# A change to a kernel

A Trainium2 kernel in raw Bass. Each change is traced through the code before it is run; then its result is given, and at the end why.

## The inputs

From the reference program:

~~~python
D_MODEL = 2048
BATCH = 1
SEQ = 256
DEPTH = 1
CHUNK = 64
N_META = 16
Q_BLOCK = 128
EPS = 1e-6
D_SSM = D_MODEL // 2
SSM_GROUP = 16
N_SSM_GROUPS = D_SSM // SSM_GROUP
SSM_STATE = 64
DT_MIN = 1e-3
DT_MAX = 1e-1
MLA_HEADS = 8
QK_NOPE = 128
QK_ROPE = 64
V_HEAD = 128
Q_LORA = 512
KV_LORA = 256
D_ATTN = MLA_HEADS * V_HEAD
ROPE_BASE = 10000.0
D_MIX = D_SSM + D_ATTN
D_IN = D_SSM + Q_LORA + KV_LORA + QK_ROPE
D_FF = 5504
CONV_W = 3
_first_inputs = first_inputs
_narrow_inputs = first_inputs
DEPTH_2 = 2
HEAD_DIM = 128
N_MIXERS = 4
HEADS_PER_MIXER = D_MODEL // HEAD_DIM // N_MIXERS
GROUP_WIDTH = HEADS_PER_MIXER * HEAD_DIM
MIX_WIDTH = N_MIXERS * GROUP_WIDTH
ROPE_THETA = 500000.0
ROPE_FRACTION = 4
NSA_KV_WIDTH = HEAD_DIM
NSA_CMP_BLOCK = 32
NSA_CMP_STRIDE = 16
NSA_CMP_HIDDEN = 256
NSA_SLC_BLOCK = 64
NSA_TOPK = 16
NSA_LOCAL_BLOCKS = 2
NSA_WINDOW = 512
DIFF_QK_DIM = HEAD_DIM // 2
D_FF_2 = 5632
CONV_WIDTH = 3
NEG_INF = -1e30
FORCE_SCORE = 1e9
def setup_inputs(seed=0):
    out = dict(first_inputs(seed))
    for name, value in second_inputs(seed + 1).items():
        if name != "x":
            out[name + "_2"] = value
    return out
def setup_inputs(seed=0):
    import zlib
    import numpy as np
    out = dict(_drawn_inputs(seed))
    spreads = {}
    factors = {'lam_re': 3.229,
     'norm_mix_pre_2': 8.0,
     'norm_mix_post_2': 8.0,
     'norm_mlp_pre_2': 8.0,
     'norm_mlp_post_2': 8.0,
     'nsa_pe_k_2': 8.0,
     'nsa_pe_v_2': 8.0,
     'nsa_cmp_k1_2': 8.0,
     'nsa_cmp_k2_2': 8.0,
     'nsa_cmp_v1_2': 8.0,
     'nsa_cmp_v2_2': 7.11,
     'fox_forget_bias_2': 8.0,
     'diff_lambda_2': 8.0,
     'diff_norm_2': 64.0,
     'mlp_conv_b_2': 28.234}
    for name, (base, spread) in spreads.items():
        noise = np.random.default_rng([zlib.crc32(name.encode()), seed]).standard_normal(out[name].shape)
        drawn = base * np.exp(spread * noise) if base else spread * noise
        out[name] = jnp.asarray(drawn.astype(out[name].dtype))
    for name, factor in factors.items():
        out[name] = (out[name] * factor).astype(out[name].dtype)
    return out
~~~

## The kernel

This version passes the check below. Parts that the changes do not touch are left out, as marked.

~~~python
import math
from contextlib import ExitStack
import concourse.bass as bass
import numpy as np
from concourse import mybir
F32 = mybir.dt.float32
F32R = mybir.dt.float32r
ALU = mybir.AluOpType
ACT = mybir.ActivationFunctionType
P = 128
D = 2048
DC = D // P
# ... lines 13 to 17 left out
T1 = META + SEQ
# ... lines 19 to 22 left out
SCALE1 = 1.0 / math.sqrt(192)
QT1 = ((0, 80), (80, 128), (208, 64))
# ... lines 25 to 31 stand in the diff
T2 = SEQ
FF2 = 5632
# ... lines 34 to 41 left out
TOKW = 272
# ... lines 43 to 47 left out
        at = [slots + h for h in range(halves)]
# ... lines 49 to 84 left out
    at = 0
# ... lines 86 to 94 left out
def front_plan():
    uses, banks = {}, 0
    for name, count, each in (("in", 15, 1), ("sums", 1, 1), ("q_b", 1, 4), ("sums", 1, 1), ("q_b", 2, 4), ("k_b", 1, 8), ("rstd_t", 1, 1),
                              ("rope", 1, 5), ("v_b", 1, 6)):
        first = sum(1 for n, _ in uses if n == name)
# ... lines 100 to 104 left out
TK = T1 - META + 2
# ... lines 106 to 112 left out
    at = 0
# ... lines 114 to 175 left out
    def at(self, name, shape, offset, dtype=F32):
        self.serial += 1
        return self.nc.alloc_sbuf_tensor_at(f"{name}_{self.serial}", shape, dtype, offset=self.base + offset)
R_RAW = 0
R_WHI = R_RAW + RAW * TILE * 4
R_X = R_WHI + RAW * TILE * 4
CH = T1 * 4
R_XN = R_X + 16 * CH
R_F = R_XN + 32 * CH
R_Y = R_F + 32 * CH
R_C = R_Y + 16 * CH
R_C_SIZE = NC2 * 4 + 64
R_V = R_C + (R_C_SIZE + 31) // 32 * 32
R_S = R_V + (max(NV1, NV2) * 4 + 31) // 32 * 32
R_END = 212864
def build(nc, ins, outs, dbg=None, upto=None):
    ctx = ExitStack()
    with ctx:
        b = Builder(nc, ctx)
        assert R_S + 24000 < R_END, (R_S, R_END)
        sem = lambda n: ctx.enter_context(nc.semaphore(n))
# ... lines 197 to 208 left out
        A = [ctx.enter_context(nc.psum_tensor(f"att{s}", [P, 512], F32)) for s in range(4)]
        stream = ins["stream"]
        class Phase:
# ... lines 212 to 218 left out
            def sem(self, name):
                s = nc.alloc_semaphore(f"{self.name}_{name}")
                self.sems.append(s)
                return s
# ... lines 223 to 233 left out
        xT = b.at("xT", [P, DC, T1], R_X)
# ... lines 235 to 239 left out
        u1 = b.at("u", [P, 16, T1], R_Y)
        cur = {"c": c1, "map": C1}
        def cst(name, n):
            at = cur["map"][name]
            return c0[:, at:at + n] if at < HEAD else cur["c"][:, at - HEAD:at - HEAD + n]
# ... lines 245 to 251 stand in the diff
        kvl = b.at("kv_lo", [P, 2, T1], R_XN + 10 * CH, F32R)
        qn = b.at("q_nope", [P, 8, T1], R_XN + 12 * CH)
        qp = b.at("q_pe", [P, 4, T1], R_XN + 20 * CH)
        kn = b.at("k_nope", [P, 8, T1], R_XN + 24 * CH)
        by_cos_ = b.at("rope_a", [P, 2, T1], R_XN)
        by_sin_ = b.at("rope_b", [P, 2, T1], R_XN + 2 * CH)
# ... lines 258 to 264 stand in the diff
        tc_ = b.at("c_products", [P, 2, 4, 4, 16], R_S + 2048)
        lat = b.at("latent", [P, 7, T1], R_S + 4096)
        kr = b.at("k_rope", [P, T1], R_S + 12288)
        R_W = R_S + 12288 + CH
# ... lines 269 to 272 left out
        R_W2 = R_W + 5 * CH + 64 * (J1 + 1)
        rstd0 = b.at("rstd_in", [P, T1], R_W2)
        rstd_q = b.at("rstd_qa", [P, T1], R_W2 + CH)
        sql = b.at("sq_latent", [P, 2, T1], R_W2 + 2 * CH)
# ... lines 277 to 284 stand in the diff
        tz = b.at("taps", [P, 2, 4, P], R_F + 16384)
        ub = [b.at("u_block", [P, BLK], at) for at in (R_F + 20480, R_W2 + 4 * CH)]
        vt = b.at("u_steps", [P, 8, 4, 16], R_F + 20480 + CH)
        vp = b.at("y_steps", [P, 4, P], R_F + 22528 + CH)
# ... lines 289 to 301 left out
        NA = len(ANGLES)
        s5raw = b.at("s5_raw", [P, 96], R_Q)
        sm = b.at("s5_small", [P, 8, PAIRS], R_Q + 384)
        pt_ = b.at("power_tmp", [P, 4, PAIRS, 3], R_Q + 384 + 1024)
# ... lines 306 to 328 stand in the diff
        U = len(units)
        with Phase("front") as ph:
            (s5_in, v_in, c_in, c_rest, s5_rest, eps_set, dt_done, decay, mag_done, angles_done, sines, step, powers, early_to,
             early_part, zeroed, late_to, late_part, d_in, x_paired, c_neg, dec_done, c_part, c_done, bparted, x_done) = (ph.sem(k) for k in (
# ... lines 333 to 335 left out
            (x_high, x_low, x_squared, x_summed, rooted, inverted, l_squared, l_added, l_summed, l_high, l_low, made, by_cos,
             swapped, by_sin) = (ph.sem(k) for k in (
                 "x_high", "x_low", "x_squared", "x_summed", "rooted", "inverted", "l_squared", "l_added", "l_summed", "l_high",
                 "l_low", "made", "by_cos", "swapped", "by_sin"))
            (b_part, b_done, e_made, e_kept, b_turned, b_kept, shifted, t_done, v_turned, v_kept, ub_turned, ub_kept, fed, parts,
# ... lines 341 to 348 stand in the diff
            gain = lambda name, c: v1[:, V1[name] + c:V1[name] + c + 1]
            ident = lambda k: cst("ident", 128)[0:k, 0:k]
# ... lines 351 to 353 left out
            def _(sp):
# ... lines 355 to 377 left out
                sp.wait_ge(x_summed, 8)
# ... lines 379 to 385 left out
                sp.dma_start(xT[:, :, :], ins["hT"].rearrange("p (c t) -> p c t", c=DC)).then_inc(reloaded, 16)
                sp.wait_ge(reloaded, 16)
            @ph.block.gpsimd
            def _(pool):
# ... lines 390 to 402 stand in the diff
                    else:
                        pool.wait_ge(mag_done, 4)
                    pool.tensor_scalar(dec[:, :, 1:J1], mags[:, 3, pair(c)].unsqueeze(2).to_broadcast([P, 4, J1 - 1]), 1.0, None,
                                       ALU.mult).then_inc(dec_done, 1)
                def c_powers(c):
# ... lines 408 to 416 left out
                    for part, (x, y, op) in enumerate(((pr, pi, ALU.add), (pi, pr, ALU.subtract))):
# ... lines 418 to 423 left out
                        pool.wait_ge(c_part, 2 * c + part + 1)
# ... lines 425 to 429 left out
                        pool.wait_ge(c_done, 2 * c + part + 1)
                def back(c):
                    cos, sin = tab[:, 0, pair(c), :], tab[:, 1, pair(c), :]
# ... lines 433 to 440 left out
                    pool.tensor_tensor(xs[:, c % 2, 0, :, 1:J1 + 1], back_[:, 0, :, :], back_[:, 1, :, :], ALU.subtract)
# ... lines 442 to 454 stand in the diff
                            x = lat[:, 0, :] if i == 0 else qp[:, i - 1, :]
# ... lines 456 to 458 left out
                            pool.tensor_tensor(by_cos_[:, i % 2, :], x, cst("cos", T1), ALU.mult).then_inc(by_cos, 1)
# ... lines 460 to 464 left out
            def _(pe):
# ... lines 466 to 469 left out
                def in_step(n, c):
                    at = slice(c * P, c * P + P)
                    return step3(bank(USE0["in", n])[:, 0:T1], whi[:, slot(n), at], wlo[:, slot(n), at], xh[:, c, :], xl[:, c, :],
# ... lines 473 to 479 stand in the diff
                    if c >= 2:
# ... lines 481 to 549 left out
                def side(n):
                    c, odd = divmod(n - S0, 2)
                    if odd:
                        if 0 <= c < 8:
                            turn_v(c)
                        if 0 <= c - 1 < 8:
                            readout(c - 1)
                        if 0 <= c < 8:
                            feed(c)
                    else:
                        if 0 <= c - 2 < 8:
                            turn_y(c - 2)
                        if 0 <= c < 8:
                            taps(c)
                            turn_b(c)
                            shift(c)
                            turn_u(c)
# ... lines 567 to 580 stand in the diff
                    pe.wait_ge(w_lo, n + 1)
                    if USE0["in", n] >= 4:
# ... lines 583 to 586 left out
                    if n == 14:
# ... lines 588 to 590 left out
                        pe.matmul(bank(use)[:, 0:T1], cst("ones", 128), sql[:, 0, :], start=True, stop=True).then_inc(l_summed, 1)
# ... lines 592 to 651 left out
                def scores(u):
# ... lines 653 to 657 left out
                    if u >= 2:
                        pe.wait_ge(masked, u - 1)
                    pe.matmul(A[u % 2][0:nq, 0:nk], qn[:, h, q0:q0 + nq], kn[:, h, 0:nk], start=True, stop=False, skip_group_check=True)
                    pe.matmul(A[u % 2][0:nq, 0:nk], qp[rows, h // 2, q0:q0 + nq], kr[rows, 0:nk], start=False, stop=True,
                              skip_group_check=True).then_inc(scored, 1)
                def turn_p(u):
                    h, i = units[u]
                    nq = QT1[i][1]
# ... lines 666 to 677 stand in the diff
                    nq = QT1[i][1]
                    pe.wait_ge(copied, u + 1)
                    if u == 0:
                        pe.wait_ge(bank_free, UB)
                    if u >= 2:
                        pe.wait_ge(taken, u - 1)
# ... lines 684 to 686 left out
                    m.then_inc(valued, 1)
# ... lines 688 to 698 left out
            def _(act):
# ... lines 700 to 743 left out
                def side(n):
                    c, odd = divmod(n - S0, 2)
                    if odd:
                        if 0 <= c < 8:
                            keep_ub(c)
                        if 0 <= c - 1 < 8:
                            keep_vp(c - 1)
                    else:
                        if 0 <= c - 2 < 6:
                            finish(c - 2)
                        if 0 <= c < 8:
                            keep_b(c)
                            keep_t(c)
                            keep_v(c)
# ... lines 758 to 766 left out
                for c in range(DC):
# ... lines 768 to 783 stand in the diff
                for n in range(NB):
# ... lines 785 to 787 left out
                    if 1 <= i < 5:
# ... lines 789 to 791 left out
                        act.activation(sql[:, min(i, 2) - 1, :], lat[:, i, :], ACT.Square).then_inc(l_squared, 1)
                    if n == 14:
# ... lines 794 to 798 left out
                        for e in range(2):
                            act.activation(sql[:, e, :], lat[:, 5 + e, :], ACT.Square).then_inc(l_squared, 1)
# ... lines 801 to 807 left out
                def weigh(u):
                    h, i = units[u]
                    nq, nk = QT1[i][1], KEYS1[i]
                    act.wait_ge(maxed, u + 1)
# ... lines 812 to 815 left out
                def copy_turned(u):
                    h, i = units[u]
                    nq = QT1[i][1]
# ... lines 819 to 833 left out
            def _(dve):
# ... lines 835 to 839 left out
                def lo(n):
                    wide = TILE if n < NB else PLAN1[n - NB][2]
                    dve.wait_ge(w_hi, n + 1)
                    dve.tensor_tensor(wlo[:, slot(n), 0:wide], raw[:, slot(n), 0:wide], whi[:, slot(n), 0:wide].bitcast(F32),
                                      ALU.subtract).then_inc(w_lo, 1)
# ... lines 845 to 865 left out
                def factors():
                    dve.wait_ge(sines, 1)
                    dve.wait_ge(mag_done, 4)
                    for a in range(2):
                        m = dve.tensor_tensor(pwc[:, a, :, :], mags[:, :, :].rearrange("p k q -> p q k"),
                                              trig[:, a, 0:4, :].rearrange("p k q -> p q k"), ALU.mult)
                    m.then_inc(powers, 1)
                    dve.wait_ge(powers, 1)
                    dve.tensor_tensor(DEN, lr_, lr_, ALU.mult)
                    link(dve.tensor_tensor(T_A, li_, li_, ALU.mult))
                    dve.tensor_scalar(T_B, pwc[:, 0, :, 0], -1.0, None, ALU.add)
                    link(dve.tensor_tensor(DEN, DEN, T_A, ALU.add))
                    link(dve.reciprocal(DEN, DEN))
                    dve.tensor_tensor(FR, T_B, lr_, ALU.mult)
                    link(dve.tensor_tensor(T_A, pwc[:, 1, :, 0], li_, ALU.mult))
                    link(dve.tensor_tensor(FR, FR, T_A, ALU.add))
                    dve.tensor_tensor(FI, pwc[:, 1, :, 0], lr_, ALU.mult)
                    link(dve.tensor_tensor(T_A, T_B, li_, ALU.mult))
                    link(dve.tensor_tensor(FI, FI, T_A, ALU.subtract))
                    dve.tensor_tensor(pwb[:, 0, :, 0], FR, DEN, ALU.mult).then_inc(powers, 1)
                    dve.tensor_tensor(pwb[:, 1, :, 0], FI, DEN, ALU.mult).then_inc(powers, 1)
                    dve.wait_ge(powers, 3)
                    f = lambda a: pwb[:, a, :, 0:1].to_broadcast([P, PAIRS, 3])
                    for k, (x, y) in enumerate(((0, 0), (1, 1), (0, 1), (1, 0))):
                        m = dve.tensor_tensor(pt_[:, k, :, :], pwc[:, y, :, 0:3], f(x), ALU.mult)
                    m.then_inc(powers, 1)
                    dve.wait_ge(powers, 4)
                    dve.tensor_tensor(pwb[:, 0, :, 1:4], pt_[:, 0, :, :], pt_[:, 1, :, :], ALU.subtract).then_inc(powers, 1)
                    dve.tensor_tensor(pwb[:, 1, :, 1:4], pt_[:, 2, :, :], pt_[:, 3, :, :], ALU.add).then_inc(powers, 1)
                def b_powers(c):
                    wide = lambda f: f.unsqueeze(3).to_broadcast([P, 4, 4, 16])
                    over = lambda f: f.unsqueeze(2).to_broadcast([P, 4, 4, 16])
                    br, bi = over(braw[:, 0, pair(c), :]), over(braw[:, 1, pair(c), :])
                    pr, pi = wide(pwb[:, 0, pair(c), :]), wide(pwb[:, 1, pair(c), :])
                    if c == 0:
                        dve.wait_ge(s5_rest, 32)
                        dve.wait_ge(zeroed, 4)
                        dve.wait_ge(powers, 6)
                    else:
                        dve.wait_ge(b_turned, 2 * c)
                        dve.wait_ge(e_made, c)
                    for part, (x, y, op) in enumerate(((br, bi, ALU.subtract), (bi, br, ALU.add))):
                        dve.tensor_tensor(tb_[:, 0, :, :, :], x, pr, ALU.mult)
                        dve.tensor_tensor(tb_[:, 1, :, :, :], y, pi, ALU.mult).then_inc(b_part, 1)
                        dve.wait_ge(b_part, 2 * c + part + 1)
                        for g in range(2):
                            m = dve.tensor_tensor(wpre[half(g), part, :, half(g)],
                                                  tb_[half(g), 0, :, :, :].rearrange("p q k c -> p q (k c)"),
                                                  tb_[half(g), 1, :, :, :].rearrange("p q k c -> p q (k c)"), op)
                        m.then_inc(b_done, 1)
                        dve.wait_ge(b_done, 2 * c + part + 1)
                def keep_taps(c):
                    dve.wait_ge(e_made, c + 1)
                    if c == 0:
                        dve.wait_ge(d_in, 16)
                    else:
                        dve.wait_ge(shifted, c)
                    dve.tensor_tensor(taps_[:, :], A[2][:, 0:64], dm[:, 64 * c:64 * c + 64], ALU.add).then_inc(e_kept, 1)
                def states(c):
                    flat = lambda x: x.rearrange("p q j -> p (q j)")
                    cos, sin = flat(tab[:, 0, pair(c), :]), flat(tab[:, 1, pair(c), :])
                    fr, fi = A[0][:, 0:BLK], A[1][:, 0:BLK]
                    dve.wait_ge(fed, c + 1)
# ... lines 929 to 935 stand in the diff
                    dve.wait_ge(parts, c + 1)
# ... lines 937 to 949 left out
                def side(n):
                    c, odd = divmod(n - S0, 2)
                    if odd:
                        if 0 <= c < 8:
                            states(c)
                    else:
                        if 0 <= c < 8:
                            keep_taps(c)
                        if 0 <= c < 7:
                            b_powers(c + 1)
                        if c - 2 in (6, 7):
                            copy_y(c - 2)
# ... lines 962 to 977 left out
                for c in range(DC):
                    dve.wait_ge(x_high, c + 1)
# ... lines 980 to 987 stand in the diff
                    if n >= 1:
                        lo(n + 2)
                    dve.wait_ge(w_used, n + 1)
                    if n == 0:
# ... lines 992 to 1008 stand in the diff
                        invert(rstd_q[:, :], 2)
# ... lines 1010 to 1024 left out
                    side(15 + i)
                for j in range(8):
                    dve.wait_ge(made, 13 + j)
                    dve.tensor_tensor(kn[:, j, :], bank(USE0["k_b", 0] + j)[:, 0:T1], rstd0[:, :], ALU.mult).then_inc(bank_free, 1)
# ... lines 1029 to 1034 stand in the diff
                    dve.wait_ge(by_cos, i + 1)
                    dve.tensor_tensor(kr[:, :] if i == 0 else qp[:, i - 1, :], by_cos_[:, i % 2, :], by_sin_[:, i % 2, :],
# ... lines 1037 to 1043 stand in the diff
                        dve.wait_ge(c_done, 16)
# ... lines 1045 to 1052 stand in the diff
                    dve.wait_ge(scored, u + 1)
                    if u >= 2:
                        dve.wait_ge(expd, u - 1)
                    dve.tensor_tensor_reduce(Sm[0:nq, u % 2, 0:nk], A[u % 2][0:nq, 0:nk], cst(("mask0", "mask1", "zero")[i], nk)[0:nq],
                                             1.0, -3e38, ALU.add, ALU.max, st[0:nq, 0, u % 4:u % 4 + 1]).then_inc(masked, 1)
# ... lines 1058 to 1071 stand in the diff
                    dve.wait_ge(valued, u + 1)
                    if u == 0:
                        dve.wait_ge(x_done, 8)
                    dve.tensor_copy(u1[:, 8 + h, q0:q0 + nq], G[u % 2][:, 0:nq]).then_inc(taken, 1)
                for s in range(U + 4):
                    if s < U:
                        mask(s)
                    if 1 <= s < U + 1:
# ... lines 1080 to 1085 stand in the diff
        R_XT, R_FT = R_XN + 2 * DC * T2 * 4, R_F + 2 * DC * T2 * 4
        by_token = b.at("by_token", [P, 4], R_XT + 992)
# ... lines 1088 to 1110 left out
        keep = slice(T1 - TK, T1)
        tail = slice(META, T1)
        last = len(PASSES1) - 1
        with Phase("back") as ph:
# ... lines 1115 to 1146 left out
            def _(pe):
# ... lines 1148 to 1171 left out
                def sum_x(c):
                    pe.wait_ge(x_squared, c + 1)
                    pe.matmul(A[2][:, 0:TK], cst("ones", 128), sq1[:, c % 4, :], start=(c == 0), stop=(c == DC - 1)).then_inc(x_summed, 1)
# ... lines 1175 to 1355 left out
            def _(dve):
                def lo(n):
                    dve.wait_ge(w_hi, n + 1)
                    dve.tensor_tensor(wlo[:, slot(n), 0:wide_of(n)], raw[:, slot(n), 0:wide_of(n)],
                                      whi[:, slot(n), 0:wide_of(n)].bitcast(F32), ALU.subtract).then_inc(w_lo, 1)
# ... lines 1361 to 1478 left out
        cur.update(c=c2, map=C2)
# ... lines 1480 to 1486 left out
        R_B = R_S + 12288
# ... lines 1488 to 1501 left out
        v4c = b.at("v4_c", [P, 2, 512], R_B + 8192)
        rope_a = b.at("rope_a2", [P, 2, T2], R_B)
        rope_b = b.at("rope_b2", [P, 2, T2], R_B + 2048)
        hidh = b.at("cmp_hidden_hi", [P, 4, 128], R_B + 4096, F32R)
# ... lines 1506 to 1512 stand in the diff
        BW = 512 + 7 * CMPW
        tbh = b.at("blocks_hi", [P, 2, BW], R_F + 4096, F32R)
        kvc = b.at("kv_compress", [P, 2, T1], R_F + 4096 + 4992)
# ... lines 1516 to 1539 left out
        def half_units():
            causal = lambda i: cst("causal", 256)[:, (1 - i) * P:256]
            key_tiles = lambda i: [(0, P), (P, P)][:i + 1]
            units = []
            for h in range(4):
                for i in range(2):
                    nk = (i + 1) * P
                    for j in range(2):
                        half = slice(64 * j, 64 * j + 64)
                        units.append(dict(scores=[(q4d[half, h, i * P:(i + 1) * P], k4d[half, h, 0:nk], 0)], nk=nk,
# ... lines 1550 to 1552 left out
                                          first=(j == 0), last=(j == 1)))
            for h in range(4):
                for i in range(2):
                    q = slice(i * P, (i + 1) * P)
                    nk = (i + 1) * P
# ... lines 1558 to 1560 left out
                    for j in range(2):
                        units.append(dict(scores=[(qr[:, h, q], kvs[:, j, 0:nk], 0)], nk=nk, mask=causal(i), keys=key_tiles(i),
                                          values=[tok[:, k, j * P:(j + 1) * P] for k in range(i + 1)],
                                          factor=gates[:, i, 3 * h + 1 + j:3 * h + 2 + j], mixer=0, h=h, i=i,
                                          first=False, last=(j == 1)))
            for h in range(4):
                for i in range(2):
                    nk = (i + 1) * P
# ... lines 1569 to 1580 left out
        def layer(l):
            units = half_units()
# ... lines 1583 to 1599 left out
            n0 = N1 + l * N2
            u0 = U1 + l * USES2
# ... lines 1602 to 1614 stand in the diff
                     "x_low", "x_squared", "x_summed", "r_turned", "u_copied", "u_scaled", "ident", "conv", "acted", "hid_done",
                     "f_high", "f_low", "d_half", "halved", "v_loaded", "gathered", "spread"))
# ... lines 1617 to 1654 left out
                def _(pe):
# ... lines 1656 to 1663 left out
                    def sum_x(c, e):
                        pe.wait_ge(x_squared, DC * e + c + 1)
                        pe.matmul(A[1][:, 0:T2], cst("ones", 128), sq_x[:, c % 8, :], start=(c == 0), stop=(c == DC - 1)).then_inc(x_summed, 1)
# ... lines 1667 to 1711 left out
                    def scores(u):
# ... lines 1713 to 1721 left out
                        if u >= 2:
                            pe.wait_ge(masked, u - 1)
                        for j, (left, right, c0) in enumerate(x["scores"]):
                            m = pe.matmul(A[u % 2][:, c0:c0 + right.shape[-1]], left, right, start=(j == 0),
                                          stop=(j == len(x["scores"]) - 1), skip_group_check=True)
# ... lines 1727 to 1737 stand in the diff
                        pe.wait_ge(copied, u + 1)
                        if x["first"] and x["group"] >= 1:
                            pe.wait_ge(taken, x["group"])
                        for j, (k0, kn) in enumerate(x["keys"]):
                            m = pe.matmul(A[3][:, 0:P], x["values"][j], PT[0:kn, u % 2, j * P:(j + 1) * P],
                                          start=(x["first"] and j == 0), stop=(x["last"] and j == len(x["keys"]) - 1))
                        m.then_inc(valued, 1)
# ... lines 1745 to 1771 left out
                    def side(z):
                        if z is None:
                            return
                        if z < 6:
                            turn_rope(z)
                        if z == 8:
                            pe.wait_ge(lm, 1)
                            pe.matmul(A[2][:, 0:2], cst("ones", 128), lamb[:, 0:2], start=True, stop=True).then_inc(lm, 1)
                        if Z_ROPE <= z < Z_ROPE + 8:
                            turn_rope(z - Z_ROPE + 6)
                        s = z - Z_UNIT
                        if 0 <= s < U:
                            scores(s)
                        if 2 <= s < U + 2:
                            turn(s - 2)
                        if 3 <= s < U + 3:
                            value(s - 3)
                        n = z - Z_NORM
                        if 1 <= n < 5:
                            pe.wait_ge(squared, n)
                            if n >= 3:
                                pe.wait_ge(d_rooted, n - 2)
                            pe.matmul(A[n % 2][:, 0:T2], cst("ones", 128), sqd[:, n - 1, :], start=True, stop=True).then_inc(rms_sum, 1)
                        q, odd = divmod(z - Z_STICK, 2)
                        if odd and 0 <= q < 6:
                            stick(q)
# ... lines 1798 to 1804 left out
                    for n, (kind, k, wide, mid, end) in enumerate(PLAN2):
# ... lines 1806 to 1824 left out
                        elif kind in ("at", "bv", "cv", "dv"):
                            cols, per, nk = (TOKW, 7, (7, 7, 2)[k]) if kind == "at" else (512, 4, 4)
# ... lines 1827 to 1876 left out
                        elif kind == "w2":
                            if k == 0:
                                pe.wait_ge(z_low, 4)
                            for e in range(4):
                                pe.wait_ge(bank_free, u0 + use + e - 3)
                                for j in range(4):
                                    lo = (4 * e + j) * P
# ... lines 1884 to 1934 left out
                def _(act):
# ... lines 1936 to 1942 left out
                    def weigh(u):
                        x = units[u]
                        nk = x["nk"]
# ... lines 1946 to 1950 left out
                    def copy_turned(u):
# ... lines 1952 to 1955 left out
                        kn = x["keys"][0][1]
# ... lines 1957 to 1987 left out
                    def side(z):
# ... lines 1989 to 2103 left out
                def _(dve):
                    def lo(n):
                        if n0 + n >= n_all:
                            return
                        wide = wide_of(n)
                        dve.wait_ge(w_hi, n0 + n + 1)
                        dve.tensor_tensor(wlo[:, slot(n), 0:wide], raw[:, slot(n), 0:wide],
                                          whi[:, slot(n), 0:wide].bitcast(F32), ALU.subtract).then_inc(w_lo, 1)
# ... lines 2112 to 2155 left out
                    def mask(u):
                        x = units[u]
                        nk = x["nk"]
                        dve.wait_ge(scored, u + 1)
                        if u >= 2:
                            dve.wait_ge(expd, u - 1)
                        dve.tensor_tensor_reduce(Sm[:, u % 2, 0:nk], A[u % 2][:, 0:nk], x["mask"], -1.0, 3e38, ALU.add, ALU.min,
                                                 st[:, 0, u % 4:u % 4 + 1]).then_inc(masked, 1)
                    def weigh(u):
                        x = units[u]
                        r = st[:, 3, u % 4:u % 4 + 1]
                        dve.wait_ge(expd, u + 1)
                        dve.reciprocal(r, st[:, 2, u % 4:u % 4 + 1]).then_inc(inv, 1)
                        if x["factor"] is not None:
                            if u == first_of[0]:
                                dve.wait_ge(gated, 1)
                            if u < first_of[0]:
                                dve.wait_ge(lm, 5)
# ... lines 2174 to 2184 stand in the diff
                        if x["last"] and x["mixer"] != 3:
                            count += 1
                            hi_of[i] = count
                    def take(u):
# ... lines 2189 to 2192 left out
                        if x["mixer"] == 3:
                            dve.wait_ge(valued, u + 1)
                            dve.tensor_copy(od[:, x["h"], q], A[3][:, 0:P]).then_inc(taken, 1)
                            return
                        dve.wait_ge(taken_hi, hi_of[u])
                        at = (slice(None), 4 * x["mixer"] + x["h"], q)
                        dve.tensor_tensor(fl2[at], A[3][:, 0:P], fh2[at].bitcast(F32), ALU.subtract).then_inc(taken, 1)
# ... lines 2200 to 2222 left out
                    def side(z):
# ... lines 2224 to 2475 left out
def _cols(w, first, count, width=P, nk=DC):
# ... lines 2477 to 2489 left out
def lay_out(x):
    first, second = [], []
# ... lines 2492 to 2562 left out
    last = np.zeros_like(vec2[0])
# ... lines 2564 to 2577 left out
    cos, sin = np.ones((P, len(positions)), np.float32), np.zeros((P, len(positions)), np.float32)
# ... lines 2579 to 2586 left out
    eye, ones = np.eye(P, dtype=f), np.ones((P, P), f)
    pos = np.arange(T1)
    chunk = np.where(pos < META, 0, 1 + (pos - META) // 64)
    inv = (f(1.0) / (f(10000.0) ** (np.arange(0, ROPE1, 2, dtype=f) / f(ROPE1)))).astype(f)
    cos, sin = _tables(pos, inv, 64)
    masks = []
    for (q0, nq), nk in list(zip(QT1, KEYS1))[:2]:
# ... lines 2594 to 2603 left out
        inv = (f(500000.0) ** (-np.arange(0, rot, 2, dtype=f) / f(rot))).astype(f)
# ... lines 2605 to 2635 left out
~~~

## The check

Each version is built for the chip and then run in the instruction-level simulator with its race detector on. The run must end, and the outputs must be finite and agree with the reference within bounds. A version can fail by a data race, a semaphore race, a deadlock, NaN or inf, wrong values, a read of memory that it has not written, or a refusal by the build. The simulator fills memory that was never written with NaN and refuses most reads of bytes that still belong to an earlier tile.

## Change 1, to the kernel above

~~~diff
--- before.py
+++ after.py
@@ -25,7 +25,9 @@
 PAIRS = 32
 J1 = T1 // 4
 ANGLES = (1, 2, 3, 4, 8, 16, 32, 64, 128, 256)
-SPANS = [(2 ** j, min(2 ** j, J1 - 2 ** j)) for j in range(7)]
+SPANS = [(j, 2 ** j, 0, min(2 ** j, J1 - 2 ** j)) for j in range(7)]
+LATE_SPANS = [*SPANS[:3], SPANS[6], *SPANS[3:5], (5, 32, 0, 16), (5, 48, 16, 16)]
+LATE_AT = {1: (0, 3), 2: (3, 4), 3: (4, 6), 5: (6, 7), 7: (7, 8)}
 S0 = 4
 LATE = (2, 6, 10)
 KEYS1 = (80, 208, 272)
@@ -245,7 +247,7 @@
         NB = TILES1["w_in"] + TILES1["q_b"] + TILES1["kv_b"]
         UB = USES0
         BLK = 4 * J1
-        sq0 = b.at("sq0", [P, 8, T1], R_Y + 8 * CH)
+        sq0 = [b.at("sq0", [P, 8, T1], at) for at in (R_Y, R_S + 4096)]
         qah = b.at("qa_hi", [P, 4, T1], R_XN, F32R)
         qal = b.at("qa_lo", [P, 4, T1], R_XN + 4 * CH, F32R)
         kvh = b.at("kv_hi", [P, 2, T1], R_XN + 8 * CH, F32R)
@@ -258,7 +260,6 @@
         Sm = b.at("masked", [P, 2, T1], R_XN)
         Pr = b.at("probs", [P, 3, T1], R_XN + 2 * CH)
         PT = b.at("probs_t", [P, 2, 3 * 128], R_XN + 5 * CH)
-        dg = b.at("diag", [P, 2, 128], R_XN + 5 * CH + 3072)
         st = b.at("stats", [P, 4, 4], R_XN + 5 * CH + 4096)
         vv = b.at("values", [P, 3, 1024], R_S)
         tb_ = b.at("b_products", [P, 2, 4, 4, 16], R_S)
@@ -277,8 +278,8 @@
         assert R_W2 + 5 * CH <= R_END - 64
         rstd_t = b.at("rstd_kv_tok", [P, 4], R_V + NV1 * 4 + 24)
         mags = b.at("magnitudes", [P, 4, PAIRS], R_V + NV1 * 4 + 56)
-        tmp_early = b.at("table_tmp_early", [P, 2, 16, 32], R_W)
-        tmp_late = b.at("table_tmp_late", [P, 2, 16, 32], R_S + 4096)
+        tmp_early = b.at("table_tmp_early", [P, 2, 16, 32], R_S + 4096)
+        tmp_late = b.at("table_tmp_late", [P, 2, 16, 16], R_S + 4096 + 4096)
         wpre = b.at("b_powers", [P, 2, 4, P], R_F)
         wbt = b.at("b_turned", [P, 2, 4, P], R_F + 4096)
         wc = b.at("c_powers", [P, 2, 2, 4, P], R_F + 8192)
@@ -306,23 +307,23 @@
         ang = b.at("angle", [P, NA * PAIRS], R_F)
         cnt = b.at("turns", [P, 2, NA * PAIRS], R_F + 2048)
         red = b.at("reduced", [P, 2, NA * PAIRS], R_F + 2048 + 4096)
-        trig = b.at("sines", [P, 2, NA, PAIRS], R_F + 2048 + 8192)
+        trig = b.at("sines", [P, 2, NA, PAIRS], R_W2 + CH)
         key_tiles = (((0, 80, 0),), ((0, 128, 0), (128, 80, 1)), ((0, 128, 0), (128, 16, 1), (144, 128, 2)))
         windows = (0, 128, T1 - 128)
         turn = lambda a, j, h, w: trig[:, a, 3 + j, 16 * h:16 * h + 16].unsqueeze(2).to_broadcast([P, 16, w])
-        def rotations(eng, h, tmp, part, level, first=0, last=len(SPANS)):
+        def rotations(eng, h, tmp, part, level, spans, first=0, last=len(SPANS)):
             cos, sin = (tab[:, a, 16 * h:16 * h + 16, :] for a in range(2))
             if first == 0:
                 eng.memset(cos[:, :, 0:1], 1.0)
                 eng.memset(sin[:, :, 0:1], 0.0).then_inc(level, 1)
-            for j in range(first, last):
-                k, w = SPANS[j]
-                eng.wait_ge(level, j + 1)
-                eng.tensor_tensor(cos[:, :, k:k + w], cos[:, :, 0:w], turn(0, j, h, w), ALU.mult)
-                eng.tensor_tensor(tmp[:, 0, :, 0:w], sin[:, :, 0:w], turn(1, j, h, w), ALU.mult)
-                eng.tensor_tensor(sin[:, :, k:k + w], cos[:, :, 0:w], turn(1, j, h, w), ALU.mult)
-                eng.tensor_tensor(tmp[:, 1, :, 0:w], sin[:, :, 0:w], turn(0, j, h, w), ALU.mult).then_inc(part, 1)
-                eng.wait_ge(part, j + 1)
+            for i in range(first, last):
+                j, k, o, w = spans[i]
+                eng.wait_ge(level, i + 1)
+                eng.tensor_tensor(cos[:, :, k:k + w], cos[:, :, o:o + w], turn(0, j, h, w), ALU.mult)
+                eng.tensor_tensor(tmp[:, 0, :, 0:w], sin[:, :, o:o + w], turn(1, j, h, w), ALU.mult)
+                eng.tensor_tensor(sin[:, :, k:k + w], cos[:, :, o:o + w], turn(1, j, h, w), ALU.mult)
+                eng.tensor_tensor(tmp[:, 1, :, 0:w], sin[:, :, o:o + w], turn(0, j, h, w), ALU.mult).then_inc(part, 1)
+                eng.wait_ge(part, i + 1)
                 eng.tensor_tensor(cos[:, :, k:k + w], cos[:, :, k:k + w], tmp[:, 0, :, 0:w], ALU.subtract)
                 eng.tensor_tensor(sin[:, :, k:k + w], sin[:, :, k:k + w], tmp[:, 1, :, 0:w], ALU.add).then_inc(level, 1)
         units = [(h, i) for h in range(HEADS1) for i in range(3)]
@@ -341,8 +342,8 @@
              turned_, scan, read, vp_kept, y_turned, y_done, y_copied) = (ph.sem(k) for k in (
                  "b_part", "b_done", "e_made", "e_kept", "b_turned", "b_kept", "shifted", "t_done", "v_turned", "v_kept",
                  "ub_turned", "ub_kept", "fed", "parts", "turned", "scan", "read", "vp_kept", "y_turned", "y_done", "y_copied"))
-            (scored, masked, maxed, expd, inv, diag, p_turned, copied, valued, taken, reloaded) = (ph.sem(k) for k in (
-                "scored", "masked", "maxed", "expd", "inv", "diag", "p_turned", "copied", "valued", "taken", "reloaded"))
+            (scored, masked, maxed, expd, inv, normed, p_turned, copied, valued, taken, reloaded) = (ph.sem(k) for k in (
+                "scored", "masked", "maxed", "expd", "inv", "normed", "p_turned", "copied", "valued", "taken", "reloaded"))
             x_in = [ph.sem(f"x_in{k}") for k in range(4)]
             slot = lambda n: n % RAW
             bank = lambda use: G[use % 4]
@@ -390,13 +391,13 @@
                 pool.memset(xs[:, :, :, :, 0:1], 0.0).then_inc(zeroed, 1)
                 pool.memset(dec[:, :, 0:1], 0.0).then_inc(zeroed, 1)
                 pool.memset(tz[:, :, :, :], 0.0).then_inc(zeroed, 1)
+                pool.wait_ge(sines, 1)
+                pool.memset(wpre[:, :, :, :], 0.0).then_inc(zeroed, 1)
                 for k in range(8):
                     pool.wait_ge(x_squared, 2 * k + 2)
-                    pool.tensor_tensor(sq0[:, 2 * k % 8, :], sq0[:, 2 * k % 8, :], sq0[:, (2 * k + 1) % 8, :], ALU.add).then_inc(x_paired, 1)
+                    pool.tensor_tensor(sq0[k // 4][:, 2 * k % 8, :], sq0[k // 4][:, 2 * k % 8, :], sq0[k // 4][:, 2 * k % 8 + 1, :], ALU.add).then_inc(x_paired, 1)
                 pool.wait_ge(s5_rest, 32)
                 pool.tensor_scalar(craw[:, 1, :, :], craw[:, 1, :, :], -1.0, None, ALU.mult).then_inc(c_neg, 1)
-                pool.wait_ge(sines, 1)
-                pool.memset(wpre[:, :, :, :], 0.0).then_inc(zeroed, 1)
                 def decay_of(c):
                     if c >= 1:
                         pool.wait_ge(scan, 2 * c)
@@ -442,13 +443,13 @@
                     pool.tensor_tensor(xs[:, c % 2, 1, :, 1:J1 + 1], back_[:, 2, :, :], back_[:, 3, :, :], ALU.add).then_inc(x_done, 1)
                 decay_of(0)
                 pool.wait_ge(x_low, DC)
-                rotations(pool, 1, tmp_late, late_part, late_to)
-                pool.wait_ge(early_to, len(SPANS) + 1)
+                pool.wait_ge(x_summed, 8)
+                rotations(pool, 0, tmp_early, early_part, early_to, SPANS)
                 pool.memset(wc[:, :, :, :, :], 0.0).then_inc(zeroed, 1)
                 pool.wait_ge(zeroed, 5)
                 c_powers(0)
                 for c in range(8):
-                    if c == 7:
+                    if c == 6:
                         pool.wait_ge(made, 12)
                         pool.wait_ge(c_rest, 16)
                         for i in range(5):
@@ -473,7 +474,7 @@
                                  c == 0, c == DC - 1)
                 def sum_x(c):
                     pe.wait_ge(x_paired, c + 1)
-                    pe.matmul(A[0][:, 0:T1], cst("ones", 128), sq0[:, 2 * c % 8, :], start=(c == 0), stop=(c == 7)).then_inc(x_summed, 1)
+                    pe.matmul(A[0][:, 0:T1], cst("ones", 128), sq0[c // 4][:, 2 * c % 8, :], start=(c == 0), stop=(c == 7)).then_inc(x_summed, 1)
                 def taps(c):
                     pe.wait_ge(b_done, 2 * c + 2)
                     pe.wait_ge(c_neg, 1)
@@ -567,14 +568,17 @@
                 pe.wait_ge(c_in, 32)
                 for n in range(2):
                     pe.wait_ge(w_lo, n + 1)
-                for c in range(DC):
+                    for c in range(8):
+                        pe.wait_ge(x_low, c + 1)
+                        in_step(n, c)
+                for c in range(8, DC):
                     pe.wait_ge(x_low, c + 1)
                     for n in range(2):
                         m = in_step(n, c)
                         if c == DC - 1:
                             m.then_inc(w_used, 1)
-                    if c >= 5 and c % 2:
-                        sum_x(c // 2 - 2)
+                    if c < 14:
+                        sum_x(c - 8)
                 sum_x(6)
                 sum_x(7)
                 for n in range(2, 15):
@@ -666,12 +670,11 @@
                     if u == 0:
                         pe.wait_ge(vp_kept, 7)
                         pe.wait_ge(ub_kept, 8)
-                    pe.wait_ge(diag, u + 1)
+                    pe.wait_ge(normed, u + 1)
                     if u >= 2:
                         pe.wait_ge(copied, u - 1)
                     for j, (k0, n, _) in enumerate(key_tiles[i]):
-                        m = pe.matmul(A[2 + u % 2][0:n, j * 128:j * 128 + nq], Pr[0:nq, u % 3, k0:k0 + n], dg[0:nq, u % 2, 0:nq],
-                                      start=True, stop=True)
+                        m = pe.transpose(A[2 + u % 2][0:n, j * 128:j * 128 + nq], Pr[0:nq, u % 3, k0:k0 + n], ident(nq))
                     m.then_inc(p_turned, 1)
                 def value(u):
                     h, i = units[u]
@@ -768,16 +771,15 @@
                     if c % 4 == 0:
                         act.wait_ge(x_in[c // 4], 16)
                     act.activation(xh[:, c, :], xT[:, c, :], ACT.Copy, scale=gain("mix", c)).then_inc(x_high, 1)
-                    if c >= 8 and c % 2 == 0:
-                        act.wait_ge(x_summed, c // 2 - 3)
-                    act.activation(sq0[:, c % 8, :], xT[:, c, :], ACT.Square).then_inc(x_squared, 1)
+                    act.activation(sq0[c // 8][:, c % 8, :], xT[:, c, :], ACT.Square).then_inc(x_squared, 1)
                     if c == 3:
                         hi(0)
+                        act.wait_ge(angles_done, 1)
+                        act.activation(trig[:, :, :, :].rearrange("p a m q -> p (a m q)"), red[:, :, :].rearrange("p a n -> p (a n)"),
+                                       ACT.Sin).then_inc(sines, 1)
+                    if c == 7:
                         hi(1)
                 hi(2)
-                act.wait_ge(angles_done, 1)
-                act.activation(trig[:, :, :, :].rearrange("p a m q -> p (a m q)"), red[:, :, :].rearrange("p a n -> p (a n)"),
-                               ACT.Sin).then_inc(sines, 1)
                 act.wait_ge(x_summed, 8)
                 act.wait_ge(eps_set, 1)
                 root(rstd0[:, :], A[0], D)
@@ -929,7 +931,7 @@
                     if c == 0:
                         dve.wait_ge(early_to, len(SPANS) + 1)
                     if c == 4:
-                        dve.wait_ge(late_to, len(SPANS) + 1)
+                        dve.wait_ge(late_to, len(LATE_SPANS) + 1)
                     for k, (x, y) in enumerate(((fr, cos), (fi, sin), (fi, cos), (fr, sin))):
                         m = dve.tensor_tensor(flat(parts_[:, k, :, :]), x, y, ALU.mult)
                     m.then_inc(parts, 1)
@@ -980,8 +982,12 @@
                     low(xl[:, c, :], xT[:, c, :], gain("mix", c), xh[:, c, :]).then_inc(x_low, 1)
                     if c == 3:
                         lo(0)
+                    if c == 7:
                         lo(1)
+                    if c == 11:
+                        factors()
                 lo(2)
+                b_powers(0)
                 invert(rstd0[:, :], 1)
                 dve.wait_ge(x_squared, DC)
                 for n in range(15):
@@ -992,17 +998,17 @@
                         dve.wait_ge(inverted, 1)
                     dst = u1[:, n, :] if n < 8 else lat[:, n - 8, :]
                     dve.tensor_tensor(dst, bank(USE0["in", n])[:, 0:T1], rstd0[:, :], ALU.mult).then_inc(bank_free, 1)
-                    if n == 1:
-                        factors()
-                        b_powers(0)
-                    if 2 <= n < 6:
-                        rotations(dve, 0, tmp_early, early_part, early_to, (0, 4, 5, 6)[n - 2], (4, 5, 6, 7)[n - 2])
                     if 11 <= n <= 13:
                         add_squares(n - 9)
                     if n == 14:
+                        keep_taps(5)
                         for c in range(4):
                             latent(c)
-                    side(n)
+                        b_powers(6)
+                    else:
+                        side(n)
+                    if n in LATE_AT:
+                        rotations(dve, 1, tmp_late, late_part, late_to, LATE_SPANS, *LATE_AT[n])
                 for i in range(3):
                     lo(17 + i)
                     if i == 0:
@@ -1029,6 +1035,8 @@
                 dve.wait_ge(swapped, 1)
                 dve.tensor_copy(rstd_t[:, 0:3], bank(USE0["rstd_t", 0])[:, 0:3]).then_inc(bank_free, 1)
                 for i in range(5):
+                    if i == 3:
+                        side(18)
                     dve.wait_ge(swapped, i + 2)
                     dve.tensor_tensor(by_sin_[:, i % 2, :], bank(USE0["rope", 0] + i)[:, 0:T1], cst("sin", T1), ALU.mult).then_inc(by_sin, 1)
                     dve.wait_ge(by_sin, 2 * i + 1)
@@ -1037,7 +1045,6 @@
                                       ALU.add).then_inc(by_sin, 1)
                     dve.wait_ge(by_sin, 2 * i + 2)
                     dve.sem_inc(bank_free, 1)
-                side(18)
                 for j in range(6):
                     dve.wait_ge(made, 21 + j)
                     if j == 0:
@@ -1045,8 +1052,6 @@
                     dve.tensor_scalar(vv[:, j // 2, (j % 2) * 512:(j % 2) * 512 + 512], bank(USE0["v_b", 0] + j)[:, :],
                                       rstd_t[:, j // 2:j // 2 + 1], None, ALU.mult).then_inc(bank_free, 1)
                 side(19)
-                lo(20)
-                lo(21)
                 def mask(u):
                     h, i = units[u]
                     nq, nk = QT1[i][1], KEYS1[i]
@@ -1058,14 +1063,13 @@
                     dve.wait_ge(masked, u + 1)
                     dve.tensor_scalar(st[0:nq, 1, u % 4:u % 4 + 1], st[0:nq, 0, u % 4:u % 4 + 1], -1.0, None, ALU.mult).then_inc(maxed, 1)
                 def weigh(u):
-                    nq = QT1[units[u][1]][1]
+                    i = units[u][1]
+                    nq, nk = QT1[i][1], KEYS1[i]
                     r = st[0:nq, 3, u % 4:u % 4 + 1]
                     dve.wait_ge(expd, u + 1)
                     dve.reciprocal(r, st[0:nq, 2, u % 4:u % 4 + 1]).then_inc(inv, 1)
                     dve.wait_ge(inv, u + 1)
-                    if u >= 2:
-                        dve.wait_ge(p_turned, u - 1)
-                    dve.tensor_scalar(dg[0:nq, u % 2, 0:nq], cst("ident", nq)[0:nq], r, None, ALU.mult).then_inc(diag, 1)
+                    dve.tensor_scalar(Pr[0:nq, u % 3, 0:nk], Pr[0:nq, u % 3, 0:nk], r, None, ALU.mult).then_inc(normed, 1)
                 def out(u):
                     h, i = units[u]
                     q0, nq = QT1[i]
@@ -1080,6 +1084,8 @@
                         weigh(s - 1)
                     if s >= 4:
                         out(s - 4)
+                    if s in (12, 18):
+                        lo(20 + s // 18)
                     if s in LATE:
                         side(20 + LATE.index(s))
         v2 = b.at("vec2", [P, NV2], R_V)
@@ -1506,7 +1512,6 @@
         hidl = b.at("cmp_hidden_lo", [P, 4, 128], R_B + 6144, F32R)
         hidg = b.at("cmp_hidden", [CMPW, 2, 256], R_B + 8192)
         Pr = b.at("probs2", [P, 3, T2], R_B + 12288)
-        dg = b.at("diag2", [P, 2, 128], R_B + 15360)
         absz = b.at("abs_z", [P, 2, STICK], R_B)
         soft = b.at("softplus", [P, 2, STICK], R_B + 3072)
         zmask = b.at("z_masked", [P, 2, STICK], R_B + 6144)
@@ -1602,13 +1607,13 @@
             n_all = N1 + LAYERS * N2
             with Phase(f"layer{l}") as ph:
                 (swapped, by_cos, by_sin, added, padded, summed, high, low, gated, fx, fe, fl_, lm, hidden, hidden_t,
-                 hidden_hi, hidden_lo, scored, masked, expd, inv, diag, turned, copied, valued, taken_hi, taken, squared,
+                 hidden_hi, hidden_lo, scored, masked, expd, inv, normed, turned, copied, valued, taken_hi, taken, squared,
                  rms_sum, d_rooted, chain, d_high, d_low, part_done, z_scored, z_abs, z_log, z_plus, z_cut, z_masked, z_sum, z_arg,
                  z_weigh, z_value, z_high, z_low, y_squared, y_summed, rooted, inverted, scaled, joined, x_high, x_low,
                  x_squared, x_summed, r_turned, u_copied, u_scaled, ident, conv, acted, hid_done, f_high, f_low, d_half,
                  halved, v_loaded, gathered, spread) = (ph.sem(k) for k in (
                      "swapped", "by_cos", "by_sin", "added", "padded", "summed", "high", "low", "gated", "fx", "fe", "fl", "lm",
-                     "hidden", "hidden_t", "hidden_hi", "hidden_lo", "scored", "masked", "expd", "inv", "diag", "turned",
+                     "hidden", "hidden_t", "hidden_hi", "hidden_lo", "scored", "masked", "expd", "inv", "normed", "turned",
                      "copied", "valued", "taken_hi", "taken", "squared", "rms_sum", "d_rooted", "chain", "d_high", "d_low",
                      "part_done", "z_scored", "z_abs", "z_log", "z_plus", "z_cut", "z_masked", "z_sum", "z_arg", "z_weigh",
                      "z_value", "z_high", "z_low", "y_squared", "y_summed", "rooted", "inverted", "scaled", "joined", "x_high",
@@ -1727,11 +1732,11 @@
                         m.then_inc(scored, 1)
                     def turn(u):
                         x = units[u]
-                        pe.wait_ge(diag, u + 1)
+                        pe.wait_ge(normed, u + 1)
                         if u >= 1:
                             pe.wait_ge(copied, u)
                         for j, (k0, kn) in enumerate(x["keys"]):
-                            m = pe.matmul(A[2][0:kn, j * P:(j + 1) * P], Pr[:, u % 3, k0:k0 + kn], dg[:, u % 2, :], start=True, stop=True)
+                            m = pe.transpose(A[2][0:kn, j * P:(j + 1) * P], Pr[:, u % 3, k0:k0 + kn], cst("ident", P))
                         m.then_inc(turned, 1)
                     def value(u):
                         x = units[u]
@@ -2174,11 +2179,9 @@
                             dve.wait_ge(inv, at_recip[u] - 1)
                             dve.tensor_tensor(r, r, x["factor"], ALU.mult).then_inc(inv, 1)
                         dve.wait_ge(inv, at_recip[u])
-                        if u >= 2:
-                            dve.wait_ge(turned, u - 1)
                         keep = x.get("valid")
-                        dve.tensor_scalar(dg[:, u % 2, :], cst("ident", P), r, keep, ALU.mult,
-                                          *([ALU.mult] if keep is not None else [])).then_inc(diag, 1)
+                        dve.tensor_scalar(Pr[:, u % 3, 0:x["nk"]], Pr[:, u % 3, 0:x["nk"]], r, keep, ALU.mult,
+                                          *([ALU.mult] if keep is not None else [])).then_inc(normed, 1)
                     hi_of = [None] * U
                     count = 0
                     for i, x in enumerate(units):
~~~

### Trace

1. The diff in order.
 - SPANS become (j, k, o, w); LATE_SPANS and LATE_AT are added.
 - sq0 becomes two 8-chunk buffers, at R_Y and R_S+4096.
 - dg goes, in both layers.
 - tmp_early moves to R_S+4096, tmp_late to R_S+8192 at width 16, and trig to R_W2+CH.
 - rotations takes a span list; Pool now builds half 0 and DVE half 1.
 - Pool waits on sines and clears wpre before the pairing; its rope block moves from c == 7 to c == 6.
 - PE reorders its first two in-steps and sum_x.
 - The diag matmul becomes pe.transpose, with Pr normalised in place.
 - ACT moves Sin into the chunk loop, and hi(1) from c == 3 to c == 7.
 - DVE moves factors, b_powers(0), side(14), side(18), lo(20) and lo(21).

2. Spans. J1 = 272/4 = 68. SPANS ends with (6, 64, 0, 4). LATE_SPANS has 8 entries: k = 1, 2, 4, 64, 8, 16, 32, 48. Is every source column built first? Entry 3 reads columns 0:4, which the memsets and k = 1 and 2 built; (5, 48, 16, 16) reads 16:32, built by k = 16, and rotates by the angle of j = 5, 128, for a shift of 32 columns. Columns 0 to 67 are covered. LATE_AT runs 0-3, 3-4, 4-6, 6-7, 7-8, which is all eight. late_to reaches 9, and states(4) at n = 13 waits for `len(LATE_SPANS) + 1` = 9. The largest w is 16, so tmp_late fits. early_to reaches 8, which states(0) at n = 5 awaits.

3. sq0. Pool pair k waits x_squared 2k+2 and adds chunk 2k%8+1 into 2k%8 of sq0[k//4]; for k = 7 that is chunks 6 and 7 of the second buffer. sum_x(c) reads the same chunk after x_paired c+1. PE issues sum_x 0 to 5 at c = 8 to 13, then 6 and 7. ACT no longer reuses a chunk, so its removed x_summed wait has nothing to protect.

4. Overlaps of sq0. CH = 1088. sq0[0] covers R_Y to R_Y+8704, which is u1 chunks 0 to 7. DVE first writes u1 after `dve.wait_ge(inverted, 1)`, which follows ACT's `act.wait_ge(x_summed, 8)`. sq0[1] covers R_S+4096 to R_S+12800: lat, tmp_early, tmp_late, vv from R_S+4096 on and the first 512 bytes of kr. Pool waits `x_summed, 8` before it writes tmp_early. DVE writes tmp_late at n = 1, lat at n = 8 and kr and vv later, all after the inversion. Where R_Q and the s5 inputs lie is left out, so an overlap with R_Y cannot be read from the printed lines.

5. Temporaries against lat. tmp_early ends at R_S+8192, where tmp_late starts. DVE waits early_to 8 at n = 5, before the first lat write at n = 8. tmp_late is last read by the span at n = 7; lat chunk 3, the first to reach R_S+8192, comes at n = 11, on the same DVE queue after intervening waits.

6. trig takes 2·10·32·4 = 2560 bytes, R_W2+1088 to R_W2+3648, over rstd_q and part of sql; ub_block at R_W2+4352 is clear. Can ACT's sql write meet a late trig read? The squares read lat[:, 1], which DVE makes at n = 9. DVE's last trig reads were confirmed by `eng.wait_ge(part, i + 1)` at n = 7, and Pool's by early_to at n = 5. Ordered.

7. R_F. red ends at R_F+8704, over the start of wc, and wpre lies on ang and cnt. The wpre clear follows Pool's sines wait, and so does the wc clear later on that queue. Sin has finished with red by then. The removed early_to wait protected trig at its old place inside wc; Pool itself now makes the early table anyway.

8. Start-up cycles. ACT at c == 3 waits angles_done. No angle work appears in DVE's loop or Pool's later lines, so its producer stands ahead of them. Pool waits sines, which needs only x_in[0] and the angles. factors at c == 11 waits sines and mag_done. b_powers(0) waits zeroed 4: three visible clears plus wpre. PE waits w_lo 2 after eight chunks of tile 0; lo(1) follows DVE's chunk 7, which needs no PE result. No cycle.

9. PE accumulates tile 0 and tile 1 in different G banks, each with start at c = 0 and stop at c = 15; sum_x uses A[0]. Each group still gets all 16 chunks.

10. Rope at c == 6. Pool now waits made 12 and does five by_cos products, so c_powers(7) probably follows them. side(18) on DVE calls keep_taps(7), which needs taps(7). DVE runs it at i == 3. By then DVE has finished i = 0, 1 and 2, so both two-slot by_cos_ buffers free in time for Pool's i = 3 and 4. Rope swap i = 4 on PE needs the bank of rope 0, already freed. Pool then reaches c_powers(7); its decay needs scan 14, from side(17). The cycle is open provided PE issues its swaps before side(18). That line is left out, but the old DVE ran keep_taps(7) after the whole rope loop, and PE's shift(7), which consumes taps_, could hardly have preceded the swaps.

11. vv at R_S overwrites tc_ and lat. The j == 0 branch keeps `dve.wait_ge(c_done, 16)`, and DVE has consumed by_cos 5 by then. That closes Pool's reads.

12. side(14) is split: n − S0 = 10, c = 5, so keep_taps(5), then the latents, then b_powers(6); copy_y does not apply. taps(5) needs b_done 12, from b_powers(5) at n = 12. The same work is done, with no wait on latent in view.

13. Transposes. Pr[0:nq, k0:k0+n] with ident(nq) gives [n, nq]; in, identity and PSUM output are all fp32, and the Trainium skill says a transpose writes the input dtype uncast and computes in.T @ identity. The second layer uses cst("ident", P) for [P, kn] to [kn, P].

14. In-place scaling. DVE waits expd u+1 and inv before rewriting Pr[u % 3, 0:nk], and PE waits normed u+1. The removed p_turned and turned waits guarded dg's two slots only. Does ACT's next exp into that slot wait for PE's read? PE read Pr before too, so that guard is needed already; its line is left out. The sum in st row 2 comes from the exp, before scaling. r and keep are per-partition scalars as before, so Pr·r transposed equals the old product.

15. lo(20) at s = 12 and lo(21) at s = 18: 20 + 12//18 = 20 and 20 + 18//18 = 21, with U+4 = 28 steps. Both are issued, in order, and w_lo reaches the same count. hi(20) could not depend on later DVE masks, because lo(20) formerly stood before all of them.

16. Forecast: the riskiest new access is sq0[1] and the temporaries sharing R_S+4096, closed by x_summed 8, early_to 8 and the n = 7 part wait. The rope reorder closes with side(18) at i == 3. What remains is the unseen R_Q placement and PE's rope order. No printed line shows a failure.

Verdict before the run: it passes the check (chance of passing: 77 in 100).

### Result

The version passed the check. It also gave the right result on a Trainium2 chip.

## Why change 1 passed

A near version failed with a data race:

~~~text
RaceCondition: Single-core race (core 0)
WRITE(table_tmp_early_42_90) without proper synchronization with prior op READ(table_tmp_late_43_91) which is DVE instruction #82, but this WRITE is only synchronized with DVE instructions through #62.
Prior Instruction I-2958 : DVE TensorTensor wait:S[front_late_part]>=1 out=[dt.float32@rotation_table_56_104_set+1089:[[4352, 128], [68, 16]]] in=[dt.float32@rotation_table_56_104_set+1089:[[4352, 128], [68, 16]], dt.float32@table_tmp_late_43_91_set:[[1024, 128], [32, 16]]] op=AluOpType.subtract 
[cut]
~~~

From that version to this one:

~~~diff
--- before.py
+++ after.py
@@ -28,5 +28,5 @@
 SPANS = [(j, 2 ** j, 0, min(2 ** j, J1 - 2 ** j)) for j in range(7)]
 LATE_SPANS = [*SPANS[:3], SPANS[6], *SPANS[3:5], (5, 32, 0, 16), (5, 48, 16, 16)]
-LATE_AT = {1: (0, 3), 2: (3, 4), 3: (4, 5), 5: (5, 6), 7: (6, 7), 9: (7, 8)}
+LATE_AT = {1: (0, 3), 2: (3, 4), 3: (4, 6), 5: (6, 7), 7: (7, 8)}
 S0 = 4
 LATE = (2, 6, 10)
@@ -280,5 +280,5 @@
         mags = b.at("magnitudes", [P, 4, PAIRS], R_V + NV1 * 4 + 56)
         tmp_early = b.at("table_tmp_early", [P, 2, 16, 32], R_S + 4096)
-        tmp_late = b.at("table_tmp_late", [P, 2, 16, 32], R_S + 4096 + 3 * CH)
+        tmp_late = b.at("table_tmp_late", [P, 2, 16, 16], R_S + 4096 + 4096)
         wpre = b.at("b_powers", [P, 2, 4, P], R_F)
         wbt = b.at("b_turned", [P, 2, 4, P], R_F + 4096)
~~~

Half 0 of the rotation table is now built by Pool through `tmp_early` and half 1 by DVE through `tmp_late`. Both start after the input sums, and no printed wait orders the late spans at n = 1 to 3 against Pool's (those from n = 5 follow the `early_to` wait in `states(0)`), so the two scratch tiles must be disjoint. Here they are. `tmp_early` takes 2·16·32·4 = 4096 bytes, R_S+4096 to R_S+8192. `tmp_late = b.at("table_tmp_late", [P, 2, 16, 16], R_S + 4096 + 4096)` takes 2048 bytes, R_S+8192 to R_S+10240.

The near version put a 4096-byte `tmp_late` at R_S+4096+3·1088 = R_S+7360, so its first 832 bytes lay in `tmp_early`. The message names that pair: a write to `table_tmp_early` against DVE I-2958, the cosine subtract of the first late span (set offset 1089 = 16·68 + 1), which reads `table_tmp_late`. The write was ordered only through DVE #62, the read is #82. The writer's own line is cut; it is likely a Pool rotation.

The new place still lies in `lat` chunks 3 to 5. `LATE_AT` ends at n = 7, before chunk 3 is written at n = 11.

The rule, that one engine's write to bytes that another engine uses through an overlapping tile must be ordered against that use, comes from the message; the Trainium skill also calls the engines unsynchronised.

The trace in hindsight. Step 5 decided it: it placed the end of `tmp_early` at R_S+8192, "where tmp_late starts", and ended the late spans at n = 7 before `lat` chunk 3 at n = 11. Both recount correctly. No step that bears on the verdict is proved false. Step 8's "needs only x_in[0] and the angles" leaves out `hi(0)`, which stands before Sin on ACT's queue. Step 4's unseen R_Q placement, step 8's producer of `angles_done`, step 10's guess that `c_powers(7)` "probably follows" with PE's unseen swap order, and step 14's unseen guard on the next exp rested on left-out lines. The pass shows no fault from any of them in the simulator, and the chip run gave the right result. Step 16 listed the waits but did not name the disjoint scratch addresses as a closer.

To carry over. When a table build is split over two engines, add up the byte ranges of both scratch tiles at their full declared shape, and check them against each other as well as against the later tile in the same space.
